# A change to a kernel

A Trainium2 kernel in raw Bass. Each change is traced through the code before it is run; then its result is given, and at the end why.

## The inputs

From the reference program:

~~~python
D_MODEL = 1024
BATCH = 1
SEQ = 256
DEPTH = 2
CHUNK = 64
N_MIXERS = 3
ROPE_THETA = 500000.0
EPS = 1e-6
NEG = -1e30
SWA_HEADS = 16
SWA_KV_HEADS = 2
SWA_HEAD_DIM = 64
SWA_WINDOW = 128
SWA_WINDOW_CHUNKS = SWA_WINDOW // CHUNK
SWA_ROT_DIM = SWA_HEAD_DIM // 4
SWA_QKV_DIM = (SWA_HEADS + 2 * SWA_KV_HEADS) * SWA_HEAD_DIM
SSM_D_INNER = 2 * D_MODEL
SSM_HEAD_DIM = 64
SSM_HEADS = SSM_D_INNER // SSM_HEAD_DIM
SSM_GROUPS = 8
SSM_STATE = 128
SSM_CONV = 4
SSM_BLOCK = CHUNK
SSM_CONV_DIM = SSM_D_INNER + 2 * SSM_GROUPS * SSM_STATE
SSM_IN_DIM = SSM_D_INNER + SSM_CONV_DIM + SSM_HEADS
MLA_HEADS = 16
MLA_Q_RANK = 768
MLA_KV_RANK = 256
MLA_NOPE_DIM = 64
MLA_ROPE_DIM = 32
MLA_V_DIM = 64
MLA_Q_BLOCK = 128
MLA_DOWN_DIM = MLA_Q_RANK + MLA_KV_RANK + MLA_ROPE_DIM
D_FF = 3584
N_EXPERTS = 8
TOP_K = 2
kernel_name = 'hybrid_swa_ssd_mla_moe_trunk'
~~~

The reference program's inputs, by name, type and shape:

~~~text
x: float32 [1, 256, 1024]
positions: int32 [1, 256]
ln_mix: float32 [2, 1024]
ln_ffn: float32 [2, 1024]
ln_final: float32 [1024]
swa_w_qkv: float32 [1, 1024, 1280]
swa_b_qkv: float32 [1, 1280]
swa_sinks: float32 [1, 16]
swa_w_o: float32 [1, 1024, 1024]
ssm_w_in: float32 [1, 1024, 6176]
ssm_conv_w: float32 [1, 4, 4096]
ssm_conv_b: float32 [1, 4096]
ssm_dt_bias: float32 [1, 32]
ssm_a_log: float32 [1, 32]
ssm_d: float32 [1, 32]
ssm_norm: float32 [1, 2048]
ssm_w_out: float32 [1, 2048, 1024]
mla_w_down: float32 [0, 1024, 1056]
mla_q_norm: float32 [0, 768]
mla_kv_norm: float32 [0, 256]
mla_w_uq: float32 [0, 768, 1536]
mla_w_ukv: float32 [0, 256, 2048]
mla_w_o: float32 [0, 1024, 1024]
ffn_w_gu: float32 [1, 1024, 7168]
ffn_w_down: float32 [1, 3584, 1024]
moe_w_router: float32 [1, 1024, 8]
moe_w_gu: float32 [1, 8, 1024, 7168]
moe_w_down: float32 [1, 8, 3584, 1024]
~~~

## The kernel

This version passes the check below. Parts that the changes do not touch are left out, as marked.

~~~python
import math
from contextlib import ExitStack
import numpy as np
import concourse.bass as bass
from concourse import mybir
ALU = mybir.AluOpType
ACT = mybir.ActivationFunctionType
F32 = mybir.dt.float32
F32R = mybir.dt.float32r
I32 = mybir.dt.int32
BF16 = mybir.dt.bfloat16
AXX = mybir.AxisListType.X
AXXY = mybir.AxisListType.XY
P = 128
T = 256
TT = T // P
D = 1024
KD = D // P
EPS = 1e-6
CH = 64
HEADS, KV, HD = 16, 2, 64
# ... lines 22 to 34 left out
CONV = 4
CT = (DI + 2 * G * N) // P
E = 8
RING = 6
SPLIT = 3
FAR = 4096.0
SLOT = 2048
QUAD = 32
CAP = 96
SMALL = 64
ROUNDS = -(-T // SMALL)
RANK_AT = (7, 0, 4, 1, 5, 2, 3, 6)
LARGE = 4
GROUPS = tuple(CAP // QUAD if r < LARGE else SMALL // QUAD for r in RANK_AT)
ROUND_ROWS = E * CAP
BLOCKS = 4
SETS = ((0, 512), (4 * 512, 384))
# ... lines 52 to 58 stand in the diff
    ctx = ExitStack()
    def sb(name, shape, dt=F32):
        align = ALIGN if math.prod(shape[1:]) >= ALIGN // 4 else 32
        return ctx.enter_context(nc.sbuf_tensor(name, shape, dt, align_bytes=align))
    def sem(name):
        return ctx.enter_context(nc.semaphore(name))
    with ctx:
# ... lines 66 to 94 left out
        def phase(**shapes):
            with ExitStack() as held:
                return [held.enter_context(nc.sbuf_tensor(name, [P, *s[0]], s[1], align_bytes=ALIGN))[:]
                        for name, s in shapes.items()]
# ... lines 99 to 102 left out
        decay_mov, decay_stat, after, ident_r = phase(
            decay_mov=((TT, REP, P), F32R), decay_stat=((2, 3, P), F32R), after=((P,), F32R), ident_r=((P,), F32R))
        hT, hT_hi, hT_lo = (sb(name, [P, KD, T], dt)[:] for name, dt in (("hT", F32), ("hT_hi", F32R), ("hT_lo", F32R)))
        slot_loaded = [sem(f"slot_loaded{r}") for r in range(RING)]
        hi_ready = sem("hi_ready")
        lo_ready = sem("lo_ready")
        chunk_used = sem("chunk_used")
        def loads_until(n):
            return sum(16 * len(stream[m]) for m in range(n % RING, n + 1, RING))
        e_loaded = [(slot_loaded[SLOT_OF[r]], loads_until(MOE0 - RING + SLOT_OF[r])) if SLOT_OF[r] < RING else
                    (sem(f"e_loaded{r}"), 0) for r in range(ERING)]
# ... lines 114 to 116 left out
        xs = sb("xs", [P, TT, D])
        ident = sb("ident", [P, P])
        tri = sb("tri", [P, P])
        tri_lt = sb("tri_lt", [P, P])
        ones = sb("ones", [P, P])
        jlt = sb("jlt", [P, E, E])
        invf = sb("invf", [P, NF])
        vT = sb("vT", [P, P])
# ... lines 125 to 132 left out
        pos_i = sb("pos_i", [P, TT], I32)
        st = sb("st", [P, 5, 8])
        trig = sb("trig", [P, 4, TT, 2 * NF])
        column = trig[:].rearrange("p a t f -> p (a t f)")
        sm = sb("sm", [P, TT, 4, HEADS])
        dts = sb("dts", [P, 12, 2 * SH])
# ... lines 139 to 159 stand in the diff
            oT_hi=((PAIRS, T), F32R), bias_q1=((512,), F32), mask_pair=((2 * CH,), BF16))
        oT_lo, = phase(oT_lo=((PAIRS, T), F32R))
# ... lines 162 to 172 left out
        _, _, e_last = phase(
            under_z=((G, TT, 256), F32), under_yT=((KI, T), F32), e_last=((SLOT,), F32))
        z, _, acc, Xdt, arg, yg_T, sq_acc, XC_last, U = phase(
            z=((G, TT, 256), F32), under_yT_lo=((KI, T), F32), acc=((4, T), F32),
            Xdt=((TT, REP * 64), F32), arg=((3, REP, P), F32), yg_T=((2, T), F32),
            sq_acc=((2, T), F32), XC_last=((4, T), F32), U=((4, T + 3), F32))
        XC = [xs[:, 0].rearrange("p (a b) -> p a b", b=T), xs[:, 1].rearrange("p (a b) -> p a b", b=T), XC_last]
# ... lines 180 to 204 stand in the diff
        def inv_of(q):
            return st[:, q, 6:8]
# ... lines 207 to 212 left out
        def rows_of(p):
            return GROUPS[p % E] * QUAD
# ... lines 215 to 227 left out
        x0_loaded, x1_loaded, ident_ready, gains0_loaded, gains0_T = map(
            sem, ("x0_loaded", "x1_loaded", "ident_ready", "gains0_loaded", "gains0_T"))
        gains0_sb, inv_ready = sem("gains0_sb"), sem("inv_ready")
        pos_loaded, vec_loaded, bc_loaded, bias_loaded, dtw_loaded = map(
            sem, ("pos_loaded", "vec_loaded", "bc_loaded", "bias_loaded", "dtw_loaded"))
        const_ready, vec_T, vec_sb = map(sem, ("const_ready", "vec_T", "vec_sb"))
        sq_done, var_done, sqrt_done, xs_done, xT_mm, hT_done, h_done = map(
            sem, ("sq_done", "var_done", "sqrt_done", "xs_done", "xT_mm", "hT_done", "h_done"))
        angle_done, trig_done, qkv_mm, qkv_sb, rope_done, qkT_mm, qkT_sb, s_mm, sm_sub, sm_exp = map(
            sem, ("angle_done", "trig_done", "qkv_mm", "qkv_sb", "rope_done", "qkT_mm", "qkT_sb", "s_mm",
                  "sm_sub", "sm_exp"))
        p_ready, pT_mm, pT_sb, o_mm, o_sb, wo_mm = map(
            sem, ("p_ready", "pT_mm", "pT_sb", "o_mm", "o_sb", "wo_mm"))
        fd_first, hn_done, hn_hi, hn_lo, inv_mm = map(sem, ("fd_first", "hn_done", "hn_hi", "hn_lo", "inv_mm"))
        f_gate, f_up, f_silu, f_h, f_T, f_Tsb = map(
            sem, ("f_gate", "f_up", "f_silu", "f_h", "f_T", "f_Tsb"))
        c_dt, c_nabs, c_e, c_u1, c_ln, c_ea, c_dtA, c_acol, c_z, c_zs = map(
            sem, ("c_dt", "c_nabs", "c_e", "c_u1", "c_ln", "c_ea", "c_dtA", "c_acol", "c_z", "c_zs"))
        c_dt_parts, c_dt_sb = sem("c_dt_parts"), sem("c_dt_sb")
        c_sums, c_sumsT, c_parts, c_stat, c_abx, c_exp0 = map(
            sem, ("c_sums", "c_sumsT", "c_parts", "c_stat", "c_abx", "c_exp0"))
        c_proj, c_u, c_pad, c_conv, c_xc, c_xT, c_cb, c_abc, c_xd, c_exp, c_m, c_y, c_yadd = map(
            sem, ("c_proj", "c_u", "c_pad", "c_conv", "c_xc", "c_xT", "c_cb", "c_abc", "c_xd",
# ... lines 251 to 267 stand in the diff
        block = ctx.enter_context(nc.Block())
        @block.sync
        def _(sp):
# ... lines 271 to 292 left out
            def expert_loads(at, e, a, b):
                for c in range(a, b):
                    sp.wait_ge(chunk_used, at * LAYER_CHUNKS + (MOE0 + c - ERING + 1))
# ... lines 296 to 309 left out
            sp.wait_ge(r_order, 1)
            rounds = sp.value_load(rounds_i[0:1, 0:1], min_val=1, max_val=ROUNDS)
            last = sp.snap(rounds * E - 1, min_val=E - 1, max_val=ROUNDS * E - 1)
            with sp.Fori(0, last) as it:
                here = sp.value_load(order_i[0:1, bass.ds(it % E, 1)], min_val=0, max_val=E - 1)
                expert_loads(it, here, ERING, LAYER_CHUNKS)
                following = sp.value_load(order_i[0:1, bass.ds(it % E + 1, 1)], min_val=0, max_val=E - 1)
# ... lines 317 to 319 left out
            for t in range(TT):
                sp.wait_ge(out_ready, t + 1)
                sp.dma_start(out[0, t * P:(t + 1) * P], xs[:, t]).then_inc(out_stored, 16)
            sp.wait_ge(out_stored, 16 * TT)
        @block.gpsimd
        def _(pool_e):
            pool_e.memset(ident[:], 0.0)
# ... lines 327 to 333 stand in the diff
            pool_e.memset(tri_lt[:], 1.0)
            pool_e.memset(ones[:], 1.0)
            pool_e.memset(jlt[:], 1.0)
            for i in range(NF):
                pool_e.memset(invf[:, i:i + 1], float(np.float32(THETA ** (-2.0 * i / ROT))))
# ... lines 339 to 349 left out
                pool_e.dma_start(dst, swa_b_qkv[0, a:a + dst.shape[-1]].partition_broadcast(P)).then_inc(bias_loaded, 16)
            for dst, src in ((sinks_in, swa_sinks), (dtb, ssm_dt_bias), (alog, ssm_a_log), (dsk, ssm_d)):
# ... lines 352 to 362 stand in the diff
            pool_e.drain()
            pool_e.memset(key_bias[:, 0:1], -FAR)
# ... lines 365 to 379 stand in the diff
                pool_e.wait_ge(c_yTsb, 2 * g + 2)
                pool_e.tensor_tensor(yg_T, yg_T, yg_T, ALU.mult)
# ... lines 382 to 394 stand in the diff
                act.dma_start(h[:, t], x[0, t * P:(t + 1) * P]).then_inc(loaded, 16)
            for a, src in ((0, ln_ffn), (16, ssm_norm), (32, ssm_conv_b)):
                rows = src.rearrange("l (k p) -> (l k) p", p=P)
                act.dma_start(vecs[a:a + rows.shape[0], :], rows).then_inc(vec_loaded, 16)
# ... lines 399 to 410 left out
            def ahead(n):
                while split[0] <= min(n, MOE0 - 1):
# ... lines 413 to 417 left out
                    act.activation(w_hi[:, m % SPLIT, 0:w], ring[:, m % RING, 0:w], ACT.Copy).then_inc(hi_ready, 1)
                    split[0] += 1
            def square(q, t):
                act.activation(xs[:, t, :], h[:, t, :], ACT.Square, accum_out=st[:, q, t:t + 1]).then_inc(sq_done, 1)
# ... lines 422 to 424 left out
            def norm_hi(q, pieces=range(4)):
                for i in pieces:
                    act.wait_ge(hT_done, 4 * q + i + 1)
                    part = (slice(None), slice((i % 2) * 4, (i % 2) * 4 + 4), slice((i // 2) * P, (i // 2 + 1) * P))
                    act.activation(hT_hi[part], hT[part], ACT.Copy).then_inc(hT_his, 1)
# ... lines 430 to 447 left out
            def heads_T(part):
                if part == 0:
                    act.wait_ge(qkT_mm, 1)
                    act.activation(kT.rearrange("p a (t n) -> p t a n", t=TT),
                                   bank[0][:].rearrange("p (t a n) -> p t a n", t=TT, a=KV), ACT.Copy).then_inc(qkT_sb, 1)
                for t in range(TT):
                    act.wait_ge(qkT_mm, 2 + 2 * part + t)
                    act.activation(qT[:, 4 * part:4 * part + 4, t * P:(t + 1) * P],
                                   bank[6 + t][:].rearrange("p (a b) -> p a b", b=P), ACT.Copy).then_inc(qkT_sb, 1)
            def exponentials(part, t):
                act.wait_ge(sm_sub, 2 * part + t + 1)
                act.activation(of_part(t, 2, part), of_part(t, 2, part), ACT.Exp)
                for p in range(2):
                    for i in range(4):
                        s = p * PAIRS + 4 * part + i
                        ins = act.activation(prob[:, t, s], bank[S_BANKS[part, t][p]][:, i * P:(i + 1) * P], ACT.Exp,
                                             scale=HD ** -0.5, bias=sm[:, t, 1, s:s + 1],
                                             accum_out=sm[:, t, 3, s:s + 1])
                ins.then_inc(sm_exp, 1)
            def weights_T(part, t):
                if part == 1:
                    act.wait_ge(o_mm, t + 1)
                for p in range(2):
                    act.wait_ge(pT_mm, 4 * part + 2 * t + p + 1)
                    s = p * PAIRS + 4 * t
                    act.activation(pT[:, s:s + 4, :], bank[S_BANKS[part, t][p]][:].rearrange("p (a b) -> p a b", b=P),
                                   ACT.Copy).then_inc(pT_sb, 1)
            def heads_out(part, t):
                act.wait_ge(o_mm, 2 * part + t + 1)
                act.activation(oT_hi[:, 4 * part:4 * part + 4, t * P:(t + 1) * P],
                               bank[O_BANK[part, t]][:].rearrange("p (a b) -> p a b", b=P), ACT.Copy).then_inc(o_sb, 1)
# ... lines 479 to 507 left out
            for j in range(NJ + 1):
# ... lines 509 to 517 left out
                if j >= 1:
                    for b in range(TT):
                        act.wait_ge(f_T, 2 * (j - 1) + b + 1)
                        act.activation(f_hT_hi[:, 4 * (j - 1):4 * j, b * P:(b + 1) * P],
                                       bank[4 + b][:].rearrange("p (a b) -> p a b", b=P),
                                       ACT.Copy).then_inc(f_This, 1)
# ... lines 524 to 542 left out
            for n in range(4):
                for t in range(TT):
                    i = 2 * n + t
                    ahead(Z0 + 2 * n + 3)
                    if n == 3:
                        act.wait_ge(hn_done, t + 1)
                        act.wait_ge(chunk_used, Z0 + 7 + t)
                        act.activation(hT_hi[:, 4 * t:4 * t + 4], hT[:, 4 * t:4 * t + 4], ACT.Copy).then_inc(hn_hi, 1)
                    act.wait_ge(*((c_z, n + 1), (chunk_used, Z0 + 2 * n + 2))[t])
                    act.activation(z[:, 2 * n:2 * n + 2, t], bank[i % 4][:].rearrange("p (g c) -> p g c", g=2),
                                   ACT.Silu, scale=inv_of(2)[:, t:t + 1]).then_inc(c_zs, 1)
            ahead(GR0 + 3)
            act.wait_ge(c_pad, 1)
            def decay_exponentials(g):
# ... lines 557 to 561 left out
                if g + 1 < G:
                    act.activation(decay_stat[:, (g + 1) % 2], decay_of, ACT.Copy,
                                   scale=of_group[:, g + 1:g + 2]).then_inc(c_stat, 1)
            for s in range(G + 2):
# ... lines 566 to 568 left out
                if s < G:
                    for i in range(2):
# ... lines 571 to 573 left out
                        for a in (2 * i, 2 * i + 1):
                            act.activation(acc[:, a], bank[i][:, (a % 2) * T:(a % 2 + 1) * T], ACT.Copy,
                                           scale=cwT[:, CONV - 1, tiles[a]:tiles[a] + 1])
                        if s >= 1:
                            act.wait_ge(c_conv, s)
                        act.activation(U[:, 2 * i:2 * i + 2, 3:], bank[i][:].rearrange("p (a b) -> p a b", b=T),
                                       ACT.Copy).then_inc(c_u, 1)
                    if s == 0:
                        act.wait_ge(c_parts, 1)
                        act.activation(decay_stat[:, 0], decay_of, ACT.Copy, scale=of_group[:, 0:1]).then_inc(c_stat, 1)
# ... lines 584 to 592 left out
                    for i, ct in enumerate(tiles):
                        act.activation(XC[s % 3][:, i], acc[:, i], ACT.Silu,
                                       bias=vT[:, 48 + ct:49 + ct]).then_inc(c_xc, 1)
# ... lines 596 to 601 left out
                if g >= 0:
                    act.wait_ge(c_gated, g + 1)
                    for k in range(2):
                        act.activation(yT_hi[:, 2 * g + k], yg_T[:, k], ACT.Copy,
                                       scale=vT[:, 32 + 2 * g + k:33 + 2 * g + k]).then_inc(c_yThi, 1)
# ... lines 607 to 613 left out
            act.dma_start(gain_row, ln_ffn[1].partition_broadcast(P)).then_inc(ffn_gain_loaded, 16)
# ... lines 615 to 619 left out
            for i in range(4):
                act.wait_ge(xT_mm, 12 + i + 1)
                part = (slice(None), slice((i % 2) * 4, (i % 2) * 4 + 4), slice((i // 2) * P, (i // 2 + 1) * P))
                act.activation(hT[part], bank[4 + i][:].rearrange("p (a b) -> p a b", b=P), ACT.Copy).then_inc(raw_T, 1)
            act.wait_ge(r_mm, 4)
            act.activation(logits_T, bank[0][0:96 + E, 0:T], ACT.Copy).then_inc(r_sb, 1)
            square(3, 1)
            act.wait_ge(var_done, 4)
            act.activation(st[:, 3, 4:6], st[:, 3, 2:4], ACT.Sqrt).then_inc(sqrt_done, 1)
            act.activation(root_table[:, 5:6], ones[:, 5:6], ACT.Exp)
            act.wait_ge(r_max, 1)
# ... lines 631 to 637 stand in the diff
            act.activation(root_table[:, 6:7], ones[:, 6:7], ACT.Silu)
            act.wait_ge(rows_ready, TT)
            act.dma_start(gain_row, ln_final.partition_broadcast(P)).then_inc(gain_loaded, 16)
            act.wait_ge(r_rounds, 1)
            rounds = act.value_load(rounds_i[0:1, 0:1], min_val=1, max_val=ROUNDS)
            def expert(it, p):
# ... lines 644 to 650 left out
                def hidden_T(s, banks):
                    act.wait_ge(m_T, it * (2 * E) + (2 * p + s + 1))
                    n = SETS[s][1] // P
                    for b in range(GROUPS[p]):
                        ins = act.activation(m_hTs[s][:, :, b], bank[banks[b]][:, 0:n * P].rearrange("p (a n) -> p a n", a=n),
                                             ACT.Copy)
# ... lines 657 to 674 stand in the diff
                        act.wait_ge(m_y, it * m_y_before(E) + (m_y_before(p) + b + 1))
                    else:
                        act.wait_ge(chunk_used, it * (E * LAYER_CHUNKS) + (MOE0 + (p + 1) * LAYER_CHUNKS))
                    if b == 0 and p > 0:
                        act.wait_ge(back_mm, it * (2 * TT * E) + 2 * TT * p)
                    for q in (2, 3):
                        quad, _, d, at = at_quad(p, 4 * b + q)
                        act.activation(yg[at, d * 256:(d + 1) * 256], bank[DOWN[b]][quad, 0:256], ACT.Copy
                                       ).then_inc(y_act, 1)
            with act.Fori(0, rounds) as it:
                for p in range(E):
                    expert(it, p)
                act.wait_ge(back_mm, it * (2 * TT * E) + 2 * TT * E)
            for n in range(2):
                for t in range(TT):
                    act.wait_ge(h_added, rounds * (2 * TT * E) + (2 * n + t + 1))
                    act.activation(xs[:, t, 512 * n:512 * (n + 1)], h[:, t, 512 * n:512 * (n + 1)], ACT.Square,
                                   accum_out=rt[:, 12, 2 * n + t:2 * n + t + 1]).then_inc(sq_final, 1)
# ... lines 693 to 695 left out
        def _(pe):
# ... lines 697 to 711 left out
            pe.transpose(bank[0][:, 0:16], gains0[0:16, :], ident[0:16, 0:16]).then_inc(gains0_T, 1)
# ... lines 713 to 750 left out
            pe.transpose(bank[7][:, P:2 * P], cwr[:], ident[:]).then_inc(vec_T, 1)
# ... lines 752 to 1075 left out
            ins.then_inc(r_logit, 1)
            turn(2, 8)
            pe.wait_ge(r_sel, 1)
            chosen = rt[:, 5].rearrange("p (t e) -> p t e", t=TT)
            pe.matmul(place[:, 0], tri_lt[:], chosen[:, 0, :], start=True, stop=True)
            pe.matmul(place[:, 1], ones[:], chosen[:, 0, :], start=True, stop=False)
            pe.matmul(place[:, 1], tri_lt[:], chosen[:, 1, :], start=False, stop=True).then_inc(r_cnt, 1)
            pe.matmul(counts, ones[:], chosen[:, 0, :], start=True, stop=False)
            pe.matmul(counts, ones[:], chosen[:, 1, :], start=False, stop=True).then_inc(r_cnt, 1)
            turn(2, 6)
# ... lines 1086 to 1095 stand in the diff
                groups = GROUPS[p]
                def have_e(c):
# ... lines 1098 to 1110 stand in the diff
                            quad = slice(q * QUAD, (q + 1) * QUAD)
                            ins = pe.matmul(bank[DOWN[n]][quad, 0:512], shares_T[0:rows_of(p - 1), t, quad],
# ... lines 1113 to 1123 stand in the diff
                        for a in range(SETS[s][1] // P):
                            ins = pe.transpose(bank[banks[b]][:, a * P:(a + 1) * P], m_hh[:, b, a * P:(a + 1) * P], ident[:])
                    ins.then_inc(m_T, 1)
                def up_or_gate(c, s, banks):
                    w, k = SETS[s][1], c % 8
                    have_e(c)
                    for b in range(groups):
                        for q in range(4):
                            quad, _, block_n, rows = at_quad(p, 4 * b + q)
# ... lines 1133 to 1136 left out
                def down(chunks):
                    for c in chunks:
                        have_e(32 + c)
                    for b in range(groups):
                        if chunks[0] == 0 and b == 2:
                            pe.wait_ge(m_h, it * (2 * E) + (2 * p + 2))
                        for c in chunks:
                            k0, k_n = down_tiles(c)
                            for k in range(k0, k0 + k_n):
                                hT_at, block_k, a = hidden_tile(k)
                                for q in range(4):
                                    quad, _, d, rows = at_quad(p, 4 * b + q)
                                    i = block_k * groups * QUAD + rows.start
                                    ins = pe.matmul(bank[DOWN[b]][quad, 0:256],
                                                    hT_at[:, a, i // P, i % P:i % P + QUAD],
                                                    e_slot(32 + c)[:, (k - k0) * D + d * 256:(k - k0) * D + (d + 1) * 256],
                                                    start=(k == 0), stop=(k == KF - 1), tile_position=(0, q * QUAD))
                            if b == groups - 1:
                                ins.then_inc(chunk_used, 1)
                        if chunks[-1] == 15 and b < groups - 1:
                            ins.then_inc(m_y, 1)
# ... lines 1158 to 1168 stand in the diff
                        pe.wait_ge(h_added, it * (2 * TT * E) + (2 * TT * p + k - 4))
                    up_or_gate(k, 0, GATE)
                    if p > 0 and k in (4, 6):
                        rows_back(k // 2 - 2)
                for k in range(KD):
                    up_or_gate(8 + k, 0, UP)
# ... lines 1175 to 1180 left out
                for k in range(KD):
                    up_or_gate(24 + k, 1, UP)
                if p > 0:
                    pe.wait_ge(h_added, it * (2 * TT * E) + (2 * TT * p + 2 * TT))
# ... lines 1185 to 1193 stand in the diff
                for chunks in down_groups(p):
                    down(chunks)
            with pe.Fori(0, rounds) as it:
                for p in range(E):
                    expert(it, p)
                pe.wait_ge(xg_sb, it * (2 * E) + (2 * E + 2))
                pe.wait_ge(shares_ready, it * E + E)
                for n in range(2):
                    pe.wait_ge(y_dve, it * y_before(E) + (6 + y_before(E - 1) + 2 * n + 2))
                    pe.wait_ge(y_act, it * y_before(E) + (6 + y_before(E - 1) + 2 * n + 2))
                    for t in range(TT):
                        pe.matmul(bank[2 * n + t][:], shares_T[0:rows_of(E - 1), t], yg[0:rows_of(E - 1), 512 * n:512 * (n + 1)],
                                  start=True, stop=True).then_inc(back_mm, 1)
                pe.wait_ge(h_added, it * (2 * TT * E) + (2 * TT * E + 2 * TT))
        @block.vector
        def _(dve):
# ... lines 1210 to 1230 left out
            def norm(q, gain_at):
                dve.wait_ge(sq_done, 2 * q + 2)
                i = root(q, D, st[:, q], var_done, sqrt_done, 1, q + 1)
                for t in range(TT):
                    dve.tensor_scalar(xs[:, t, :], h[:, t, :], i[:, t:t + 1], None, ALU.mult).then_inc(xs_done, 1)
# ... lines 1236 to 1261 left out
            def raw_gain(q, i, gain_at):
                dve.wait_ge(xT_mm, 4 * q + i + 1)
                k = gain_at + 4 * (i % 2)
                dve.tensor_tensor(hT[piece(i)], bank[4 + i][:].rearrange("p (a b) -> p a b", b=P),
                                  vT[:, k:k + 4].unsqueeze(2).to_broadcast([P, 4, P]), ALU.mult).then_inc(hT_done, 1)
            dve.wait_ge(gains0_T, 1)
            dve.tensor_copy(vT[:, 0:16], bank[0][:, 0:16]).then_inc(gains0_sb, 1)
# ... lines 1269 to 1290 left out
            inv = inverse(st[:, 0], sqrt_done, 1)
# ... lines 1292 to 1352 left out
            scale = HD ** -0.5
# ... lines 1354 to 1375 left out
            def out_lo(part, t):
                dve.wait_ge(o_sb, 2 * part + t + 1)
                at = (slice(None), slice(4 * part, 4 * part + 4), slice(t * P, (t + 1) * P))
# ... lines 1379 to 1478 left out
            dve.tensor_copy(dt_parts, bank[6][:, 0:T]).then_inc(c_dt_sb, 1)
# ... lines 1480 to 1516 left out
            for half in range(2):
                dve.tensor_tensor(hT[:, 4 * half:4 * half + 4], hT[:, 4 * half:4 * half + 4],
                                  bank[5][:, 0:T].unsqueeze(1).to_broadcast([P, 4, T]), ALU.mult).then_inc(hn_done, 1)
# ... lines 1520 to 1532 left out
            def decay_parts():
# ... lines 1534 to 1542 left out
                dve.tensor_scalar(left, left, lower, None, ALU.mult)
                dve.drain()
                dve.scalar_tensor_tensor(left, rounded, upper, left, ALU.mult, ALU.add)
# ... lines 1546 to 1552 stand in the diff
                dve.tensor_tensor(decay_mov, arg[:, 2, 0:TT].unsqueeze(2).to_broadcast([P, TT, REP, P]),
                                  of_head.unsqueeze(1).unsqueeze(3).to_broadcast([P, TT, REP, P]),
                                  ALU.mult).then_inc(c_parts, 1)
# ... lines 1556 to 1630 left out
            dve.wait_ge(r_logit, 1)
# ... lines 1632 to 1647 left out
            dve.tensor_scalar(r2[5], r2[3], 1.5, None, ALU.is_lt).then_inc(r_sel, 1)
            inv = inverse(st[:, 3], sqrt_done, 4)
            dve.wait_ge(column_ready, 1)
            dve.wait_ge(r_cnt, 1)
# ... lines 1652 to 1658 stand in the diff
            key, rank, small, reach, reach2, over, base, step = (rk[:, i] for i in range(8))
            rank_is = cmp8[:, 0].rearrange("p t j -> p (t j)")[:, 0:E * E].rearrange("p (e j) -> p e j", e=E)
            based = cmp8[:, 0].rearrange("p t j -> p (t j)")[:, E * E:2 * E * E].rearrange("p (e j) -> p e j", e=E)
            taken = cmp8[:, 1].rearrange("p t j -> p (t j)")[:, 0:E * E].rearrange("p (e j) -> p e j", e=E)
            dve.scalar_tensor_tensor(key, counts, float(E), key_bias[:], ALU.mult, ALU.add)
            dve.tensor_reduce(rt[:, 7, 0:TT], r3[0], AXX, ALU.max)
# ... lines 1665 to 1670 left out
            dve.tensor_tensor(r3[1], r3[1], inv.unsqueeze(2).to_broadcast([P, TT, E]), ALU.mult).then_inc(r_max, 1)
# ... lines 1672 to 1689 left out
            dve.tensor_scalar(rounds_i[:], rk[:, 8, 0:1], 1.0, None, ALU.add).then_inc(r_rounds, 1)
# ... lines 1691 to 1704 left out
            dve.tensor_copy(order_i[:, E:E + 1], rk[:, 9, 0:1]).then_inc(r_order, 1)
# ... lines 1706 to 1709 left out
            dve.scalar_tensor_tensor(r2[6], r2[14], 3 * CAP - 0.5, r2[6], ALU.is_gt, ALU.add)
# ... lines 1711 to 1713 left out
            dve.tensor_tensor(r3[6], r3[6], r3[9], ALU.add)
            dve.drain()
# ... lines 1716 to 1723 stand in the diff
                                         ALU.mult).then_inc(rows_ready, 1)
            dve.wait_ge(r_exp, 1)
            dve.tensor_tensor(r2[4], r2[2], r2[5], ALU.mult)
            dve.drain()
            dve.tensor_reduce(rt[:, 8, 0:TT], r3[4], AXX, ALU.add)
# ... lines 1729 to 1732 left out
            dve.tensor_reduce(gates[:], by_choice[:], AXX, ALU.add)
            dve.drain()
            dve.tensor_tensor(gates[:], gates[:], rt[:, 8, 0:TT].unsqueeze(1).to_broadcast([P, 2, TT]), ALU.mult)
            dve.sem_inc(y_dve, 6)
# ... lines 1737 to 1762 stand in the diff
                dve.tensor_tensor(hh, hh, bank[(2 * n + t) if p == E - 1 else DOWN[n]][:], ALU.add).then_inc(h_added, 1)
            def expert(it, p):
                def hidden(s, w):
                    dve.wait_ge(chunk_used, it * (E * LAYER_CHUNKS) + (MOE0 + p * LAYER_CHUNKS + 16 * s + 16))
                    dve.wait_ge(m_silu, it * (2 * E) + (2 * p + s + 1))
                    if s == 1:
                        dve.wait_ge(m_T, it * (2 * E) + (2 * p + 1))
# ... lines 1770 to 1788 stand in the diff
                    else:
                        dve.wait_ge(chunk_used, it * (E * LAYER_CHUNKS) + (MOE0 + (p + 1) * LAYER_CHUNKS))
                    for q in (0, 1):
                        quad, _, d, rows = at_quad(p, 4 * b + q)
                        dve.tensor_copy(yg[rows, d * 256:(d + 1) * 256], bank[DOWN[b]][quad, 0:256]).then_inc(y_dve, 1)
# ... lines 1794 to 1799 left out
            dve.wait_ge(sq_final, 4)
# ... lines 1801 to 1823 left out
~~~

## The check

Each version is built for the chip and then run in the instruction-level simulator with its race detector on. The run must end, and the outputs must be finite and agree with the reference within bounds. A version can fail by a data race, a semaphore race, a deadlock, NaN or inf, wrong values, a read of memory that it has not written, or a refusal by the build. The simulator fills memory that was never written with NaN and refuses most reads of bytes that still belong to an earlier tile. The race detector takes semaphore waits and drains, with what follows from them, as order. Queue order serves between TensorE's matmuls and transposes, except in the row-tile case below; on another engine it does not order a compute instruction's write after an earlier compute instruction's read, whatever the distance. It also counts as data races, when nothing orders them, two engines on one PSUM bank and 32-partition quadrant, reads included; two matmuls from different row tiles of one tiling mode into one bank and quadrant; and two Pool instructions in which different Q7 cores both read or both write the same 16 partitions, the cores being counted from each operand's start partition. A wait on an engine's compute instruction covers its earlier compute instructions. Most reads of SBUF or PSUM bytes last written under another tensor's name are refused, padding included.

## Change 1, to the kernel above

~~~diff
--- before.py
+++ after.py
@@ -52,7 +52,6 @@
 ERING = 16
 SLOT_OF = (13, 14, 15, 0, 1, 2, 3, 4, 5, 6, 7, 8, 9, 10, 11, 12)
 LAYER_CHUNKS = 48
-CLEARED = 2 * (ROUNDS * E * CAP // P + 1)
 def build(nc, x, positions, ln_mix, ln_ffn, ln_final, swa_w_qkv, swa_b_qkv, swa_sinks, swa_w_o,
           ssm_w_in, ssm_conv_w, ssm_conv_b, ssm_dt_bias, ssm_a_log, ssm_d, ssm_norm, ssm_w_out,
           ffn_w_gu, ffn_w_down, moe_w_router, moe_w_gu, moe_w_down, out):
@@ -139,21 +138,18 @@
         rt = sb("rt", [P, 16, TT * E])
         acol = dts[:, 10:12].rearrange("p a b -> p (a b)")
         root_table = sb("root_table", [P, 8])
-        zeros = sb("zeros", [P, 512])
+        decay_of = sb("decay_of", [P, 3, P])[:]
         choice = sb("choice", [P, 2, TT, E])
         by_choice = sb("by_choice", [P, 2, TT, E])
         gates = sb("gates", [P, 2, TT])
         slots = sb("slots", [P, 2, TT])
-        slots_i = sb("slots_i", [P, 2, TT], I32)
         rounds_i = sb("rounds_i", [P, 1], I32)
         order_i = sb("order_i", [P, E + 1], I32)
         rank_at = sb("rank_at", [P, E])
         base_at = sb("base_at", [P, E])
         number = sb("number", [P, E])
-        slot_at = sb("slot_at", [P, E])
         key_bias = sb("key_bias", [P, E])
         rk = sb("rk", [P, 12, E])
-        xg_rows = nc.dram_tensor("xg_rows", (ROUNDS * E + 1, CAP, D), F32).ap()
         qkv, kd, qT, kT, vmid, prob, pT, oT_hi, bias_q1, mask_pair = phase(
             qkv=((TT, QKV), F32), kd=((TT, KV, 2, HD), F32), qT=((PAIRS, T), F32), kT=((KV, T), F32),
             vmid=((KV * HD,), F32), prob=((TT, HEADS, P), F32), pT=((HEADS, P), F32),
@@ -180,25 +176,20 @@
         yT_hi, yT_lo = phase(yT_hi=((KI, T), F32R), yT_lo=((KI, T), F32R))
         skip = rt[:, 10]
         dt_parts = acc[:, 0]
-        m_sg, m_hh, m_hT_a, m_hT_b, xgT, sel_first, logits_T, _, xg, yg, gain_row, cmp8 = phase(
+        m_sg, m_hh, m_hT_a, m_hT_b, xgT, sel_first, logits_T, sel, gated, shares_T, _, yg, gain_row, cmp8 = phase(
             m_sg=((3, 512), F32), m_hh=((3, 512), F32), m_hT_a=((4, 3, P), F32), m_hT_b=((3, 3, P), F32),
-            xgT=((KD, CAP), F32), sel_first=((TT, P), F32), logits_T=((T,), F32), under_xg=((4224,), F32),
-            xg=((D,), F32), yg=((D,), F32), gain_row=((D,), F32), cmp8=((2, TT, E * E), F32))
+            xgT=((KD, CAP), F32), sel_first=((TT, SMALL), F32), logits_T=((T,), F32), sel=((TT, CAP), F32),
+            gated=((2, TT, CAP), F32), shares_T=((TT, P), F32), under_yg=((4224,), F32), yg=((D,), F32), gain_row=((D,), F32), cmp8=((2, TT, E * E), F32))
         m_hTs = (m_hT_a, m_hT_b)
         part_masks = sm[:].rearrange("p a b c -> p (a b c)")
         top, bot, not_bot, upper, lower = (part_masks[:, i:i + 1] for i in range(5))
         of_head, of_group, fold = part_masks[:, 8:8 + REP], part_masks[:, 16:16 + G], part_masks[:, 32:32 + SH]
-        decay_of = zeros[:, 0:3 * P].rearrange("p (b s) -> p b s", b=3)
         bank = [ctx.enter_context(nc.psum_tensor(f"bank{i}", [P, 512], F32)) for i in range(8)]
         GATE, UP, DOWN = (0, 1, 2), (3, 4, 5), (6, 7, 5)
         FIRST_AT = [(6, 0), (5, 0), (5, 1), (4, 0), (4, 1), (4, 2), (3, 0), (3, 1)]
         FIRST_DONE = (1, 2, 2, 3, 3, 3, 4, 4)
-        first_rows = [bank[b][:, P * a:P * a + CAP] for b, a in FIRST_AT]
+        first_rows = [bank[b][:, P * a:P * a + SMALL] for b, a in FIRST_AT]
         logits_T = logits_T[0:96 + E]
-        diag_slots, diag_gates = (xs[:, 0, 512 * i:512 * (i + 1)].rearrange("p (i t n) -> p i t n", i=2, t=TT) for i in range(2))
-        all_slots, all_gates = (xs[:, 1, 512 * i:512 * (i + 1)].rearrange("p (i t n) -> p i t n", i=2, t=TT) for i in range(2))
-        shares = xs[:, 0, 0:512].rearrange("p (i t n) -> p i t n", i=2, t=TT)
-        shares_T = xs[:, 0, 512:512 + T].rearrange("p (t n) -> p t n", t=TT)
         counts, place = bank[0][:, 0:E], bank[7][:, 0:2 * E].rearrange("p (t e) -> p t e", t=TT)
         def of_part(t, q, part):
             return sm[:, t, q].rearrange("p (a x i) -> p x a i", a=2, x=2)[:, part]
@@ -251,17 +242,15 @@
                   "c_exp", "c_m", "c_y", "c_yadd"))
         c_gated, c_sq, c_norm, c_var, c_sqrt, c_yTsb = map(
             sem, ("c_gated", "c_sq", "c_norm", "c_var", "c_sqrt", "c_yTsb"))
-        r_logit, r_max, r_exp, r_sel, r_cnt, r_rounds, r_order, r_slots = map(
-            sem, ("r_logit", "r_max", "r_exp", "r_sel", "r_cnt", "r_rounds", "r_order", "r_slots"))
+        r_logit, r_max, r_exp, r_sel, r_cnt, r_rounds, r_order = map(
+            sem, ("r_logit", "r_max", "r_exp", "r_sel", "r_cnt", "r_rounds", "r_order"))
         rwg_ready, column_ready, so_first, raw_T, r_mm, r_sb, sel_ready, first_mm = map(
             sem, ("rwg_ready", "column_ready", "so_first", "raw_T", "r_mm", "r_sb", "sel_ready", "first_mm"))
-        shares_ready, diag_ready, spread_mm, back_mm, h_added, sq_final = map(
-            sem, ("shares_ready", "diag_ready", "spread_mm", "back_mm", "h_added", "sq_final"))
-        rows_ready, rows_sent, xg_loaded, xg_T, xg_sb = map(
-            sem, ("rows_ready", "rows_sent", "xg_loaded", "xg_T", "xg_sb"))
+        shares_ready, pass_sel, shares_mm, back_mm, h_added, sq_final = map(
+            sem, ("shares_ready", "pass_sel", "shares_mm", "back_mm", "h_added", "sq_final"))
+        rows_ready, xg_mm, xg_sb = map(sem, ("rows_ready", "xg_mm", "xg_sb"))
         m_silu, m_h, m_T, m_Tsb, m_y, y_act, y_dve = map(
             sem, ("m_silu", "m_h", "m_T", "m_Tsb", "m_y", "y_act", "y_dve"))
-        zeros_ready, rows_cleared = map(sem, ("zeros_ready", "rows_cleared"))
         out_ready, out_stored = map(sem, ("out_ready", "out_stored"))
         ffn_gain_loaded, gain_loaded = map(sem, ("ffn_gain_loaded", "gain_loaded"))
         hT_his, hT_los, o_los, f_This, c_yThi = map(sem, ("hT_his", "hT_los", "o_los", "f_This", "c_yThi"))
@@ -327,7 +316,6 @@
             pool_e.drain()
             pool_e.affine_select(out=ident[:], in_=ident[:], compare_op=ALU.not_equal, fill=1.0, base=0,
                                  pattern=[[-1, P]], channel_multiplier=1).then_inc(ident_ready, 1)
-            pool_e.memset(zeros[:], 0.0).then_inc(zeros_ready, 1)
             pool_e.memset(mask_pair[:, 0:CH], 1.0)
             pool_e.memset(mask_pair[:, CH:], -1e30)
             pool_e.memset(tri[:], 1.0)
@@ -352,11 +340,9 @@
                 pool_e.dma_start(dst[:], src[0].partition_broadcast(P)).then_inc(bc_loaded, 16)
             pool_e.dma_start(rw[:], moe_w_router[0].rearrange("(k p) e -> p k e", p=P)).then_inc(bc_loaded, 16)
             pool_e.dma_start(dtw[:], block_of(ssm_w_in[0], 0, KD, C0 + G * N, SH)).then_inc(dtw_loaded, 16)
-            pool_e.wait_ge(zeros_ready, 1)
             pool_e.wait_ge(f_gate, 1)
-            pool_e.iota(base_at[:], [[CAP, E]], base=0, channel_multiplier=0, allow_small_or_imprecise_dtypes=True)
+            pool_e.iota(base_at[:], [[CAP, E]], base=-int(FAR), channel_multiplier=0, allow_small_or_imprecise_dtypes=True)
             pool_e.iota(number[:], [[1, E]], base=0, channel_multiplier=0, allow_small_or_imprecise_dtypes=True)
-            pool_e.iota(slot_at[:], [[CAP, E]], base=0, channel_multiplier=1, allow_small_or_imprecise_dtypes=True)
             pool_e.iota(key_bias[:], [[-1, E]], base=0, channel_multiplier=0, allow_small_or_imprecise_dtypes=True)
             for p, rank in enumerate(RANK_AT):
                 pool_e.memset(rank_at[:, p:p + 1], float(rank))
@@ -365,15 +351,6 @@
             pool_e.drain()
             pool_e.iota(column, [[1, P]], base=-int(FAR), channel_multiplier=0,
                         allow_small_or_imprecise_dtypes=True).then_inc(column_ready, 1)
-            xg_flat = xg_rows.rearrange("i p d -> (i p) d")
-            for i in range(ROUNDS * E * CAP // P):
-                for a in range(2):
-                    pool_e.dma_start(xg_flat[i * P:(i + 1) * P, 512 * a:512 * (a + 1)], zeros[:]
-                                     ).then_inc(rows_cleared, 16)
-            for a in range(2):
-                pool_e.dma_start(xg_rows[ROUNDS * E][:, 512 * a:512 * (a + 1)], zeros[0:CAP, :]
-                                 ).then_inc(rows_cleared, 16)
-            pool_e.wait_ge(rows_cleared, CLEARED * 16)
             pool_e.wait_ge(c_pad, 1)
             pool_e.memset(sq_acc, 0.0)
             for g in range(G):
@@ -382,13 +359,6 @@
                 pool_e.drain()
                 pool_e.tensor_tensor(sq_acc, sq_acc, yg_T, ALU.add).then_inc(c_sq, 1)
                 pool_e.drain()
-            pool_e.wait_ge(rows_ready, TT)
-            pool_e.wait_ge(r_slots, 1)
-            for t in range(TT):
-                for i in range(2):
-                    pool_e.indirect_dma_start(xg_rows.rearrange("i p d -> (i p) d"),
-                                              bass.IndirectOffsetOnAxis(slots_i[:, i, t:t + 1], 0),
-                                              xs[:, t], None).then_inc(rows_sent, 16)
         @block.scalar
         def _(act):
             for t, loaded in enumerate((x0_loaded, x1_loaded)):
@@ -631,7 +601,7 @@
             act.activation(rt[:, 2], rt[:, 1], ACT.Exp).then_inc(r_exp, 1)
             for k in range(KD):
                 act.wait_ge(first_mm, FIRST_DONE[k])
-                ins = act.activation(xgT[:, k], first_rows[k], ACT.Copy, scale=vT[:, 24 + k:25 + k])
+                ins = act.activation(xgT[:, k, 0:SMALL], first_rows[k], ACT.Copy, scale=vT[:, 24 + k:25 + k])
                 if k % 4 == 3:
                     ins.then_inc(xg_sb, 1)
             act.sem_inc(y_act, 6)
@@ -657,18 +627,15 @@
                     ins.then_inc(m_Tsb, 1)
                 rows = rows_of(p + 1)
                 gate(0, 512)
-                if p == 0:
-                    act.wait_ge(rows_sent, 16 * 2 * TT)
-                act.dma_start(xg[0:rows], xg_rows[it * E + (p + 1)][0:rows]).then_inc(xg_loaded, 16)
                 hidden_T(0, UP)
                 gate(1, 384)
                 hidden_T(1, GATE)
                 if p == E - 1:
                     load_roots(4)
                 for i in range(2):
-                    act.wait_ge(xg_T, it * (2 * E) + (2 * p + i + 1))
+                    act.wait_ge(xg_mm, it * (2 * E) + (2 * p + i + 1))
                     act.activation(xgT[:, 4 * i:4 * i + 4, 0:rows],
-                                   bank[UP[i]][:].rearrange("p (a n) -> p a n", a=4)[:, :, 0:rows],
+                                   bank[UP[i]][:, 0:4 * CAP].rearrange("p (a n) -> p a n", a=4)[:, :, 0:rows],
                                    ACT.Copy).then_inc(xg_sb, 1)
                 for b in range(GROUPS[p]):
                     if b < GROUPS[p] - 1:
@@ -1086,10 +1053,11 @@
             pe.wait_ge(sel_ready, 1)
             for k in range(KD):
                 for t in range(TT):
-                    ins = pe.matmul(first_rows[k], h[:, t, k * P:(k + 1) * P], sel_first[:, t, 0:CAP],
+                    ins = pe.matmul(first_rows[k], h[:, t, k * P:(k + 1) * P], sel_first[:, t],
                                     start=(t == 0), stop=(t == TT - 1))
                 if k in (0, 2, 5, 7):
                     ins.then_inc(first_mm, 1)
+            pe.wait_ge(rows_ready, TT)
             pe.wait_ge(r_rounds, 1)
             rounds = pe.value_load(rounds_i[0:1, 0:1], min_val=1, max_val=ROUNDS)
             def expert(it, p):
@@ -1098,13 +1066,22 @@
                     each = LAYER_CHUNKS // ERING * 16
                     loaded, before = e_loaded[c % ERING]
                     pe.wait_ge(loaded, it * (E * each) + (before + p * each + 16 * (c // ERING + 1)))
-                def rows_T():
+                def rows_next():
                     n = rows_of(p + 1)
+                    pe.wait_ge(pass_sel, it * E + (p + 1))
                     for k in range(KD):
-                        ins = pe.transpose(bank[UP[k // 4]][:, k % 4 * P:k % 4 * P + n], xg[0:n, k * P:(k + 1) * P],
-                                           ident[0:n, 0:n])
+                        for t in range(TT):
+                            ins = pe.matmul(bank[UP[k // 4]][:, k % 4 * CAP:k % 4 * CAP + n], xs[:, t, k * P:(k + 1) * P],
+                                            sel[:, t, 0:n], start=(t == 0), stop=(t == TT - 1))
                         if k % 4 == 3:
-                            ins.then_inc(xg_T, 1)
+                            ins.then_inc(xg_mm, 1)
+                def pass_shares():
+                    n = rows_of(p)
+                    for t in range(TT):
+                        for i in range(2):
+                            ins = pe.matmul(bank[UP[t]][0:n, 4 * CAP:512], gated[:, i, t, 0:n], ident[:],
+                                            start=(i == 0), stop=(i == 1))
+                    ins.then_inc(shares_mm, 1)
                 def rows_back(t):
                     for n in range(2):
                         for q in range(4):
@@ -1113,11 +1090,6 @@
                                             yg[0:rows_of(p - 1), 512 * n:512 * (n + 1)], start=True, stop=True,
                                             tile_position=(0, q * QUAD))
                         ins.then_inc(back_mm, 1)
-                def spread():
-                    pe.wait_ge(diag_ready, it + 1)
-                    for b, diag in ((6, diag_slots), (7, diag_gates)):
-                        ins = pe.matmul(bank[b][:], ones[:], diag.rearrange("p i t n -> p (i t n)"), start=True, stop=True)
-                    ins.then_inc(spread_mm, 1)
                 def hidden_T(s, banks):
                     pe.wait_ge(m_h, it * (2 * E) + (2 * p + s + 1))
                     for b in range(groups):
@@ -1158,11 +1130,9 @@
                 for k in range(KD):
                     if k % 4 == 0:
                         pe.wait_ge(xg_sb, it * (2 * E) + (2 * p + k // 4 + 1))
-                    if k == (1 if p == 1 else 4):
+                    if k == 4:
                         pe.wait_ge(y_act, it * y_before(E) + (6 + y_before(p)))
                         pe.wait_ge(y_dve, it * y_before(E) + (6 + y_before(p)))
-                    if p == 1 and k == 1:
-                        spread()
                     if p > 0 and k == 4:
                         pe.wait_ge(shares_ready, it * E + p)
                     if p > 0 and k in (4, 6):
@@ -1185,9 +1155,9 @@
                 down((0, 1))
                 down((2,))
                 down((3,))
-                pe.wait_ge(xg_loaded, it * (16 * E) + 16 * (p + 1))
                 hidden_T(1, GATE)
-                rows_T()
+                rows_next()
+                pass_shares()
                 for c in range(4, 8):
                     down((c,))
                 pe.wait_ge(m_Tsb, it * (2 * E) + (2 * p + 2))
@@ -1546,7 +1516,6 @@
                 dve.drain()
                 dve.tensor_copy(ident_r, ident[:])
                 dve.tensor_scalar(after, tri_lt[:], -float(2 ** 100), None, ALU.mult)
-                dve.wait_ge(rows_cleared, CLEARED * 16)
                 dve.tensor_scalar(decay_of, left, bot, top, ALU.mult, ALU.add)
                 dve.tensor_scalar(arg[:, 2, 0:TT], left[:, 0:TT], top, not_bot, ALU.mult, ALU.add)
                 dve.drain()
@@ -1652,7 +1621,7 @@
             dve.scalar_tensor_tensor(rt[:, 11, 0:TT], r3[5][:, :, 0], -FAR, place[:, :, 0], ALU.mult, ALU.add)
             dve.drain()
             for t in range(TT):
-                ins = dve.tensor_scalar(sel_first[:, t, 0:CAP], column[:, 0:CAP], rt[:, 11, t:t + 1], inv[:, t:t + 1], ALU.is_equal,
+                ins = dve.tensor_scalar(sel_first[:, t], column[:, 0:SMALL], rt[:, 11, t:t + 1], inv[:, t:t + 1], ALU.is_equal,
                                         ALU.mult)
             ins.then_inc(sel_ready, 1)
             dve.wait_ge(r_cnt, 2)
@@ -1716,8 +1685,6 @@
             dve.tensor_tensor(by_choice[:], choice[:], r3[6].unsqueeze(1).to_broadcast([P, 2, TT, E]), ALU.mult)
             dve.drain()
             dve.tensor_reduce(slots[:], by_choice[:], AXX, ALU.add)
-            dve.drain()
-            dve.tensor_copy(slots_i[:], slots[:]).then_inc(r_slots, 1)
             dve.wait_ge(ffn_gain_loaded, 16)
             for t in range(TT):
                 dve.scalar_tensor_tensor(xs[:, t], h[:, t], inv[:, t:t + 1], gain_row, ALU.mult,
@@ -1737,26 +1704,28 @@
             dve.sem_inc(h_added, 2 * TT)
             dve.wait_ge(r_rounds, 1)
             rounds = dve.value_load(rounds_i[0:1, 0:1], min_val=1, max_val=ROUNDS)
-            def spread(it):
-                dve.drain()
-                dve.wait_ge(rows_sent, 16 * 2 * TT)
+            def selections(p):
+                own, following = rows_of(p), rows_of(p + 1)
                 for i in range(2):
                     for t in range(TT):
-                        dve.tensor_scalar(diag_slots[:, i, t], ident[:], slots[:, i, t:t + 1], None, ALU.mult)
-                        ins = dve.tensor_scalar(diag_gates[:, i, t], ident[:], gates[:, i, t:t + 1], None, ALU.mult)
-                ins.then_inc(diag_ready, 1)
-            def spread_copies(it):
-                dve.wait_ge(spread_mm, it + 1)
-                for b, at in ((6, all_slots), (7, all_gates)):
-                    dve.tensor_copy(at.rearrange("p i t n -> p (i t n)"), bank[b][:])
-                dve.tensor_scalar(slots[:], slots[:], -float(ROUND_ROWS), None, ALU.add)
-                dve.drain()
-            def shares_of(p):
-                rows = slice(0, rows_of(p))
-                dve.scalar_tensor_tensor(shares[rows], all_slots[rows], slot_at[rows, p:p + 1], all_gates[rows],
-                                         ALU.is_equal, ALU.mult)
-                dve.drain()
-                dve.tensor_tensor(shares_T[rows], shares[rows, 0], shares[rows, 1], ALU.add).then_inc(shares_ready, 1)
+                        dve.tensor_scalar(gated[:, i, t, 0:own], column[:, 0:own], slots[:, i, t:t + 1],
+                                          gates[:, i, t:t + 1], ALU.is_equal, ALU.mult)
+                dve.drain()
+                dve.tensor_scalar(slots[:], slots[:], -float(CAP), None, ALU.add)
+                dve.drain()
+                for t in range(TT):
+                    dve.tensor_scalar(sel[:, t, 0:following], column[:, 0:following], slots[:, 0, t:t + 1], None,
+                                      ALU.is_equal)
+                dve.drain()
+                for t in range(TT):
+                    ins = dve.scalar_tensor_tensor(sel[:, t, 0:following], column[:, 0:following], slots[:, 1, t:t + 1],
+                                                   sel[:, t, 0:following], ALU.is_equal, ALU.add)
+                ins.then_inc(pass_sel, 1)
+            def shares_of(it, p):
+                dve.wait_ge(shares_mm, it * E + (p + 1))
+                for t in range(TT):
+                    ins = dve.tensor_copy(shares_T[0:rows_of(p), t], bank[UP[t]][0:rows_of(p), 4 * CAP:512])
+                ins.then_inc(shares_ready, 1)
             def added(it, p, n, t, b):
                 dve.wait_ge(back_mm, it * (2 * TT * E) + (2 * TT * p + b + 1))
                 hh = h[:, t, 512 * n:512 * (n + 1)]
@@ -1770,19 +1739,14 @@
                     for b in range(GROUPS[p]):
                         ins = dve.tensor_tensor(m_hh[:, b, 0:w], m_sg[:, b, 0:w], bank[UP[b]][:, 0:w], ALU.mult)
                     ins.then_inc(m_h, 1)
-                if p == 1:
-                    spread_copies(it)
-                    shares_of(0)
                 if p > 0:
                     for t in range(TT):
                         for n in range(2):
                             added(it, p - 1, n, t, 2 * t + n)
                 hidden(0, 512)
-                if p == 0:
-                    spread(it)
                 hidden(1, 384)
-                if p > 0:
-                    shares_of(p)
+                selections(p)
+                shares_of(it, p)
                 for b in range(GROUPS[p]):
                     if b < GROUPS[p] - 1:
                         dve.wait_ge(m_y, it * m_y_before(E) + (m_y_before(p) + b + 1))
~~~

### Trace

1. The diff, hunk by hunk.
- CLEARED goes.
- `zeros` becomes `decay_of` [P,3,P]; `slots_i`, `slot_at` and DRAM `xg_rows` go.
- The MoE phase drops `xg`, shrinks `sel_first` to SMALL, and adds `sel`, `gated`, `shares_T`, `under_yg`. The `diag_*`, `all_*` and `shares` views of `xs` go.
- `first_rows` is 64 wide.
- Semaphores: `r_slots`, `diag_ready`, `spread_mm`, `rows_sent`, `xg_loaded`, `xg_T`, `zeros_ready`, `rows_cleared` go; `pass_sel`, `shares_mm`, `xg_mm` arrive.
- Pool: the zero fill, clearing DMAs and scatter go; `base_at` starts at -4096.
- Scalar: the `xg` load goes; `xgT` is copied from `bank[UP[i]][:, 0:4 * CAP]` after `xg_mm`.
- Tensor: `rows_T` becomes `rows_next` plus `pass_shares`, both in banks UP; `spread` goes; a wait on `rows_ready` is added.
- Vector: `selections` and a new `shares_of` replace the spread code.

2. Do the removed semaphores leave orphan waits? `zeros_ready` and `rows_cleared` lose their increments together with the waits on Pool and Vector. `rows_sent` goes from Scalar and Vector, `xg_loaded` and `spread_mm` go from both sides. No printed wait names a deleted semaphore. The dropped `rows_cleared` wait guarded `zeros` under `decay_of`; the new `decay_of` has its own bytes, first written by Vector's `dve.tensor_scalar(decay_of, left, bot, top, ...)`.

3. Do the moved buffers fit and are they clean? In fp32 per partition, the parts before `sel` sum to 1536+1536+1536+1152+768+128+256 = 6912 (alignment padding aside). Then `sel` ends at 7104, `gated` at 7488, `shares_T` at 7744, `under_yg` at 11968, `yg` at 12992. The old `yg` ended at 13312, so nothing grows. The expert slot `e_last` occupies 8192 to 10240, inside `under_yg`, so weight loads do not touch the new buffers. `sel`, `gated` and `shares_T` are written over `0:following`, `0:own` and `0:rows_of(p)` before PE reads those same ranges.

4. Is the slot arithmetic right? `base_at` is -4096 + 96p and `column` is -4096 + j. For p=0 `gated` compares `slots` unshifted; then `slots` drops by 96 and `sel` picks position 1. For p=7 eight drops make 768 = ROUND_ROWS, and position 0 of the next round is selected with `rows_of(8)` = 64. The widths run 64, 96, 64, 96, 64, 96, 96, 64. The scheme is consistent on the printed lines.

5. Can the new waits block? Vector runs `hidden(1, 384)`, then `selections(p)` with no wait, and increments `pass_sel` to it*8+p+1. PE waits for that in `rows_next` after `hidden_T(1, GATE)`, which needs `m_h` from that same `hidden`. Vector then waits `shares_mm` at it*8+p+1, which PE posts in `pass_shares` with no further wait. Trips p=0, p=3 and p=7 give 1, 4, 8 on both sides. There is no cycle here.

6. Are `gated`, `sel` and `shares_T` rewritten safely? `selections(p+1)` follows `shares_of(it, p)`, which waited for `shares_mm`; that wait covers PE's earlier `rows_next`, hence the reads of `sel` too. `shares_T` is rewritten in `shares_of(p)` after `added(it, p - 1, ...)` has waited for the `back_mm` of all users of the old shares. Closed for p>0. The next UP writes come after PE's `pe.wait_ge(shares_ready, it * E + p)`, so Vector's bank reads end first.

7. What do `rows_next` and `pass_shares` do inside one bank? UP is (3, 4, 5). `rows_next` at p=0 has n=96: k=0..3 fills bank 3 at columns 0, 96, 192, 288, and k=4..7 fills bank 4; the last column is 384. `pass_shares` writes `bank[UP[t]][0:n, 4 * CAP:512]`, columns 384 to 511, with n=64 for p=0. It uses `start=True` on i=0. By the Trainium skill's page on PSUM, that clears the bits of the whole bank on those quadrants but keeps the data; the row groups are already complete, so values survive.

8. Who else is on banks 3 and 4 at that time? After k=3, PE does `ins.then_inc(xg_mm, 1)`, giving 1 at p=0. Scalar waits `act.wait_ge(xg_mm, ... + (2 * p + i + 1))`, which is 1 for i=0, and then reads `bank[UP[i]][:, 0:4 * CAP]`, bank 3 on all four quadrants. PE meanwhile goes on through k=4..7 and directly into `pass_shares`, whose t=0 matmul writes bank 3, quadrants 0 and 1. Does anything make that matmul wait for Scalar's copy? The completion of that copy is `xg_sb`. PE's waits on it are at the head of the next expert and after the expert loop, both later. The body of `pass_shares` has no `wait_ge`; the only wait in `rows_next` is `pass_sel`, posted by Vector before the rows exist. So nothing orders Scalar's read against PE's write.

9. Does using disjoint columns excuse it? No. The PSUM page of the Trainium skill says a different address in the same bank and quadrant still collides, and the check counts two engines on one bank and quadrant, reads included. Bank 4 has the same pair: Scalar's i=1 read starts at `xg_mm` 2, posted after k=7, and the t=1 matmul of `pass_shares` follows with no wait.

10. Vector adds a second pair. `shares_of` waits for `shares_mm` only and reads `bank[UP[t]][0:rows_of(p), 4 * CAP:512]`, while Scalar may still be reading columns 0 to 383 of the same bank. `shares_mm` covers PE's work but not Scalar's reads, so these two reads are also unordered.

11. Remaining places. PE's first `rows_next` reads `xs` after `pe.wait_ge(rows_ready, TT)`, which Vector posts after writing both tiles; `xs` is no longer overlaid by shares. Scalar's first copies of 64 columns wait on `first_mm`, and expert 0 uses 64 rows, so `xgT` columns 64 to 95 are not read unwritten. The operands of the new matmuls are SBUF fp32 with PSUM outputs of at most 128 columns, which is legal.

12. Weighing. Layout, counts and values hold on the printed lines, and no block is expected. The unordered Scalar read and PE write on banks 3 and 4 occurs in the first expert of the first round, by order rather than by timing, and Scalar against Vector follows. The forecast is a data race through a PSUM bank conflict, met first at `pass_shares` for p=0.

Verdict before the run: it fails with a data race (chance of passing: 4 in 100).

### Result

The version failed with a data race.

~~~text
PsumBankConflict: PSUM bank conflict (core 0): Activation READ(bank3) and the earlier PE WRITE(bank3) both use PSUM bank 3, partitions 0-31, and nothing orders them: the earlier instruction is PE instruction #3316 and engine Activation is only synchronized with PE instructions through #3306.
Prior Instruction I-5943 :  PE Matmult out=[dt.float32@bank3_set+384:[[512, 64], [1, 128]]] in=[dt.float32@ident_set:[[128, 128], [1, 128]], dt.float32@gated_set+192:[[384, 128], [1, 64]]] start_tensor_calc=False stop_tensor_calc=True tile_size=(128, 64) tile_position=(0, 0) 
Current Instruction I-1877 : ACT Activation wait:S[xg_mm]>=R[Activation_tmp_1860] out=[dt.float32@xgT_set:[[768, 128], [1, 384]]] in=[dt.float32@bank3_set:[[512, 128], [1, 384]], 0, 1, 0] func=ActivationFunctionType.Copy  update:S[xg_sb]++1
~~~

## Trying a fix

Step 8 found this. PE I-5943 writes `bank3` columns 384 to 511 in `pass_shares`; Activation I-1877 reads columns 0 to 383 after `xg_mm`. PE must wait on `xg_sb` before each bank, which also orders Vector's later read.

~~~diff
--- before.py
+++ after.py
@@ -1079,4 +1079,5 @@
                     n = rows_of(p)
                     for t in range(TT):
+                        pe.wait_ge(xg_sb, it * (2 * E) + (2 * p + t + 3))
                         for i in range(2):
                             ins = pe.matmul(bank[UP[t]][0:n, 4 * CAP:512], gated[:, i, t, 0:n], ident[:],
~~~

The initial row copies give `xg_sb` 2, so expert 0 waits for 3 before bank 3 and 4 before bank 4. `shares_mm` then carries Scalar's completed reads to Vector. Scalar's copies need only `m_T` and `xg_mm`, both posted earlier by PE, so no printed cycle appears. The left-out `load_roots`, the unseen slot arithmetic and some later ordering fault hidden by the first one remain risks, but smaller than the case for passing. Chance of passing: 85 in 100.

The patched version passed the check.

The run confirms that two waits on `xg_sb` order Scalar's reads and, through `shares_mm`, Vector's; neither wait was tested alone, and the patched version was not run on a chip. The patch cures the fault. Each bank's share matmuls now come after Scalar's copy of that bank, and the `down` calls behind `pass_shares` come after both copies; the bank 3 matmuls may still run beside the copy of bank 4. "need only `m_T` and `xg_mm`" counts printed waits; `gate` and `load_roots`, left out, also precede the copies.

## Why change 1 failed

The deciding rule stands in the check and on the Trainium skill's PSUM page: accesses by two engines conflict by bank and 32-partition quadrant, whatever their columns.

Before the change `rows_T` was PE's last write to these banks ahead of Scalar's copies, and the next one came behind the `xg_sb` waits of the following expert or, after the last expert, behind the `xg_sb` wait that follows the expert loop. The shares were then built in SBUF.

A chip would be harmed whenever the accesses overlap: the PSUM page reports a collision error and mostly wrong reads. How often they overlap here was not run.

The trace in hindsight. The forecast was right, by the reported cause: step 8 decided it, naming the banks, quadrants and missing wait. Step 7 is false in "the last column is 384"; four groups of 96 end at column 383, as step 10 has it. Steps 3 and 4 partly rest on left-out lines: the sizes G and KI, and the computation of `slots`.

The result settles the bank 3 pair of Scalar and PE. The bank 4 pair of step 9 and the Vector pair of step 10 were not reported, though the code supports both. The patched version orders both: PE waits for Scalar's copy of each bank before writing there, and Vector reads only after `shares_mm`.

To carry over. When new matmul outputs are put in spare columns of a PSUM bank that another engine has already been released to read, check for a wait on that reader's completion, since the bank and quadrant count, not the columns.
